# A change to a kernel

A Trainium2 kernel in Tile for eight cores. Each change is traced through the code before it is run; then its result is given, and at the end why.

## The inputs

From the reference program:

~~~python
D_MODEL = 1024
BATCH = 1
SEQ = 1024
DEPTH = 1
DEC_BATCH = 1
DEC_SEQ = 256
PAST_LEN = 128
D_CONV = D_MODEL
CONV_WIDTH = 3
D_MLSTM = D_MODEL
N_MLSTM_HEADS = 4
HEAD_DIM = D_MLSTM // N_MLSTM_HEADS
CHUNK = 128
N_GATE_SLOTS = 4
D_IN = 4 * D_CONV + 5 * D_MLSTM + N_GATE_SLOTS * N_MLSTM_HEADS + 2 * D_MODEL
EPS = 1e-6
NEG_BIG = -1e30
kernel_name = "hybrid_conv_mlstm_bidir_encoder"
_drawn_inputs = setup_float32
def setup_float32(seed: int = 0) -> dict:
    key = jax.random.key(0)
    ks = jax.random.split(key, 20)
    f32 = jnp.float32
    D = D_MODEL
    nrm = lambda k, shape, s: jax.random.normal(k, shape, f32) * s
    forget_base = 3.0 + jnp.linspace(0.0, 3.0, N_MLSTM_HEADS, dtype=f32)
    b_gates = jnp.stack([
        nrm(ks[0], (DEPTH, N_MLSTM_HEADS), 0.1),
        forget_base + nrm(ks[1], (DEPTH, N_MLSTM_HEADS), 0.1),
        nrm(ks[2], (DEPTH, N_MLSTM_HEADS), 0.1),
        forget_base + nrm(ks[3], (DEPTH, N_MLSTM_HEADS), 0.1),
    ], axis=1)
    return {
        "x_prompt": nrm(ks[4], (BATCH, SEQ, D), 1.0),
        "x_sample": nrm(ks[5], (DEC_BATCH, DEC_SEQ, D), 1.0),
        "c_prompt": nrm(ks[6], (BATCH, D), 1.0),
        "c_sample": nrm(ks[7], (DEC_BATCH, D), 1.0),
        "w_ada": nrm(ks[8], (DEPTH, D, 3 * D), 0.1 * D ** -0.5),
        "b_ada": nrm(ks[9], (DEPTH, 3 * D), 0.02),
        "norm_g": 1.0 + nrm(ks[10], (DEPTH, D), 0.02),
        "w_in": nrm(ks[11], (DEPTH, D, D_IN), D ** -0.5),
        "b_gates": b_gates,
        "conv_w": nrm(ks[12], (DEPTH, CONV_WIDTH, D_CONV), CONV_WIDTH ** -0.5),
        "conv_b": nrm(ks[13], (DEPTH, D_CONV), 0.02),
        "mh_norm_g": 1.0 + nrm(ks[14], (DEPTH, D_MLSTM), 0.02),
        "w_proj_conv": nrm(ks[15], (DEPTH, D_CONV, D), D_CONV ** -0.5),
        "w_proj_mlstm": nrm(ks[16], (DEPTH, D_MLSTM, D), D_MLSTM ** -0.5),
        "w_out": nrm(ks[17], (DEPTH, D, D), D ** -0.5),
        "final_norm_g": 1.0 + nrm(ks[18], (D,), 0.02),
    }
def setup_float32(seed=0):
    import zlib
    import numpy as np
    out = dict(_drawn_inputs(seed))
    spreads = {}
    factors = {'b_ada': 6.929,
     'norm_g': 8.0,
     'b_gates': 4.101,
     'conv_b': 172.109,
     'mh_norm_g': 200.0,
     'w_proj_mlstm': 3.117,
     'final_norm_g': 22.149}
    for name, (base, spread) in spreads.items():
        noise = np.random.default_rng([zlib.crc32(name.encode()), seed]).standard_normal(out[name].shape)
        drawn = base * np.exp(spread * noise) if base else spread * noise
        out[name] = jnp.asarray(drawn.astype(out[name].dtype))
    for name, factor in factors.items():
        out[name] = (out[name] * factor).astype(out[name].dtype)
    return out
def setup_inputs():
    return {k: jnp.asarray(v).astype(jnp.bfloat16) for k, v in setup_float32(0).items()}
~~~

## The kernel

This version passes the check below.

~~~python
import numpy as np
import concourse.bass as bass
import concourse.tile as tile
from concourse import mybir
from concourse.replica_groups import get_cc_xor_peer_info
BF = mybir.dt.bfloat16
F16 = mybir.dt.float16
F32 = mybir.dt.float32
ALU = mybir.AluOpType
ACT = mybir.ActivationFunctionType
AX = mybir.AxisListType
EPS = 1e-6
NEG = -1.0e30
NCH = 12
G8 = [list(range(8))]
ALLAX = ("core_a", "core_b", "hbm")
def input_shard_spec():
    return {
        "w_ada": (None, None, ALLAX),
        "b_ada": (None, ALLAX),
    }
def _tables():
    ident = np.eye(128, dtype=np.float32)
    s = np.arange(128)[:, None]
    t = np.arange(128)[None, :]
    mf = np.where(s <= t, 0.0, -NEG).astype(np.float32)
    mb = np.where(s >= t, 0.0, -NEG).astype(np.float32)
    const = np.concatenate([ident, mf, mb, (s <= t).astype(np.float32), (s >= t).astype(np.float32)], axis=1)
    sel = np.zeros((2, 256), np.float32)
    sel[0, :128] = 1.0
    sel[1, 128:] = 1.0
    core = np.zeros((8, 128, 4), np.float32)
    for p in range(8):
        core[p, :, 0] = p % 2
        core[p, :, 1] = 1 - p % 2
        core[p, :, 2] = 16.0 * (p % 2)
        core[p, :, 3] = 16.0 * (1 - p % 2)
    return const, ident.astype(np.float16), sel, core
def kernel(tc, ins, outs):
    nc = tc.nc
    const_np, identh_np, sel_np, core_np = _tables()
    const_d = nc.inline_tensor(const_np, name="const_tab")
    identh_d = nc.inline_tensor(identh_np, name="identh_tab")
    sel_d = nc.inline_tensor(sel_np, name="sel_tab")
    core_d = nc.inline_tensor(core_np, name="core_tab")
    V, S, PE, GP, SP = nc.vector, nc.scalar, nc.tensor, nc.gpsimd, nc.sync
    x_p, x_s = ins["x_prompt"], ins["x_sample"]
    w_in = ins["w_in"]
    COL = dict(cb=0, cc=1024, cx=2048, cz=3072, q=4096, k=5120, v=6144, o=7168, mz=8192)
    GPRE, GMERGE = 9216, 9232
    with (
        tc.sbuf_pool(name="sb", bufs=1) as sb,
        tc.sbuf_pool(name="wk", bufs=2) as wk,
        tc.psum_pool(name="ps", bufs=1) as ps,
    ):
        def pmm(shape, dt=F32, name="mm"):
            return ps.tile(shape, dt, tag="mm", bufs=6, name=name)
        def ptr(shape, dt=F32, name="tr"):
            return ps.tile(shape, dt, tag="tr", bufs=2, name=name)
        ET = mybir.EngineType
        order = tc.manual_schedule(engines={ET.PE, ET.DVE, ET.Activation, ET.SP, ET.Pool})
        order.__enter__()
        wada = sb.tile([128, 8, 384], BF, name="wada", tag="wadagm")
        cT = sb.tile([128, 2, 8], BF, name="cT")
        S.dma_start(out=cT[:, 0, :], in_=ins["c_prompt"][0, :].rearrange("(p j) -> p j", j=8))
        S.dma_start(out=cT[:, 1, :], in_=ins["c_sample"][0, :].rearrange("(p j) -> p j", j=8))
        badar = sb.tile([1, 384], BF, name="badar")
        SP.dma_start(out=badar[:], in_=ins["b_ada"][:, :])
        ng8 = sb.tile([8, 128], BF, name="ng8")
        SP.dma_start(out=ng8[:], in_=ins["norm_g"][0, :].rearrange("(i p) -> i p", p=128))
        SP.dma_start(out=wada[:], in_=ins["w_ada"][0].rearrange("(p j) c -> p j c", j=8))
        identh = sb.tile([128, 128], F16, name="identh")
        SP.dma_start(out=identh[:], in_=identh_d[:, :])
        def pvec(name, src, n, dt=BF):
            t_ = sb.tile([128, n], dt, name=name)
            GP.dma_start(out=t_[:], in_=src)
            return t_
        wg16 = sb.tile([128, 8, 16], BF, name="wg16")
        GP.dma_start(out=wg16[:], in_=w_in[0, :, GPRE:GPRE + 16].rearrange("(k p) c -> p k c", p=128))
        bg = sb.tile([128, 16], BF, name="bg")
        GP.dma_start(out=bg[:], in_=ins["b_gates"].rearrange("o a b -> o (a b)").to_broadcast([128, 16]))
        pid = nc.partition_id()
        hh = pid // 2
        rr = pid % 2
        xt = []
        for tb in range(5):
            t_ = sb.tile([128, 1024], BF, name=f"x{tb}", tag=f"x{tb}")
            src = x_p[0, bass.ds(rr * 512 + tb * 128, 128), :] if tb < 4 else x_s[0, bass.ds(rr * 128, 128), :]
            S.dma_start(out=t_[:], in_=src)
            xt.append(t_)
        S.preload_act_table_set("natural_log_exp_and_others")
        ss = sb.tile([128, 6], F32, name="ss")
        V.memset(ss[:], 1024.0)
        epsc = sb.tile([128, 1], F32, name="epsc")
        V.memset(epsc[:], EPS)
        vt = sb.tile([128, 5, 257], BF, name="vt")
        V.memset(vt[:, :, 256:257], 1.0)
        onesf = sb.tile([128, 128], F32, name="onesf")
        V.memset(onesf[:], 1.0)
        onesr = sb.tile([2, 1], F32, name="onesr")
        V.memset(onesr[:], 1.0)
        onesb = sb.tile([128, 1], BF, name="onesb")
        V.memset(onesb[:], 1.0)
        onesr2 = sb.tile([1, 2], BF, name="onesr2")
        V.memset(onesr2[:], 1.0)
        identb = sb.tile([128, 128], BF, name="identb")
        V.tensor_copy(out=identb[:], in_=identh[:])
        ngb = sb.tile([128, 8], F32, name="ngb")
        hv = V.partition_id() // 2
        pmod = ptr([128, 3, 2], name="pmod")
        png = ptr([128, 8], name="png")
        PE.matmul(png[:], lhsT=ng8[:], rhs=identb[0:8, 0:8], start=True, stop=True)
        V.tensor_copy(out=ngb[:], in_=png[:])
        for i in range(3):
            for j in range(8):
                PE.matmul(pmod[:, i, :], lhsT=wada[:, j, i * 128:(i + 1) * 128], rhs=cT[:, :, j], start=(j == 0), stop=False)
            PE.matmul(pmod[:, i, :], lhsT=badar[:, i * 128:(i + 1) * 128], rhs=onesr2[:], start=False, stop=True)
        mymod = sb.tile([128, 6], F32, name="mymod")
        modi = V.tensor_copy(out=mymod[:].rearrange("p (i c) -> p i c", c=2), in_=pmod[:])
        allmod = sb.tile([128, 8, 6], F32, name="allmod")
        with tc.collective(replica_groups=G8, shared_outs=[allmod[:]], sems=1) as cc:
            cc.remote_dma_broadcast_einops(allmod[:], mymod[:], remote_sem=cc.sems[0], repeat="R p f -> S p R f")
            cc.wait_inc(cc.sems[0], 16, acquire=[allmod[:]])
        def gated(eng, out, in_):
            i_ = eng.dma_start(out=out, in_=in_)
            tc.add_manual_dep(i_.ins, modi.ins.name, mybir.DependencyInfo(mybir.DependencyClass.Sync, mybir.DependencyReason.DATA), reason="after the modulation send")
            return i_
        def wchunk(name):
            return sb.tile([128, 8, 260], BF, name=name, tag="wch", bufs=NCH)
        def wload(name, src, gate_=False):
            t_ = wchunk(name)
            (gated if gate_ else SP.dma_start)(*((SP,) if gate_ else ()), out=t_[:, :, 0:256], in_=src.rearrange("(k p) c -> p k c", p=128))
            return t_
        def wcols(name, off):
            return wload(name, w_in[0, :, bass.ds(hh * 256 + off, 256)], True)
        wvg = wchunk("wvg")
        gated(SP, wvg[:, :, 0:256], w_in[0, :, bass.ds(hh * 256 + COL["v"], 256)].rearrange("(k p) c -> p k c", p=128))
        wkk = wcols("wk", COL["k"])
        xh = sb.tile([2, 1024], BF, name="xh", tag="xhs")
        gated(SP, xh[0:1, :], x_p[0, bass.ds(512 - rr, 1), :])
        gated(SP, xh[1:2, :], x_s[0, bass.ds(128 - rr, 1), :])
        const = sb.tile([128, 640], F32, name="const")
        gated(SP, const[:], const_d[:, :])
        identf = const[:, 0:128]
        ident2 = identf[0:2, 0:2]
        wq = wcols("wq", COL["q"])
        sel = sb.tile([2, 256], F32, name="sel")
        gated(SP, sel[:], sel_d[:, :])
        u01 = sb.tile([128, 4], F32, name="u01")
        gated(SP, u01[:], core_d[bass.ds(pid, 1), :, :].rearrange("o p c -> (o p) c"))
        wmz = wcols("wmz", COL["mz"])
        wo = wcols("wo", COL["o"])
        wcc = wcols("wcc", COL["cc"])
        wcx = wcols("wcx", COL["cx"])
        wcb = wcols("wcb", COL["cb"])
        wcz = wcols("wcz", COL["cz"])
        cw = sb.tile([128, 2, 3], BF, name="cw")
        for i in range(3):
            gated(GP, cw[:, :, i], ins["conv_w"][0, i, bass.ds(hh * 256, 256)].rearrange("(b p) -> p b", p=128))
        cbias = sb.tile([128, 2], BF, name="cbias")
        gated(GP, cbias[:], ins["conv_b"][0, bass.ds(hh * 256, 256)].rearrange("(b p) -> p b", p=128))
        mhg = sb.tile([128, 2], BF, name="mhg")
        gated(GP, mhg[:], ins["mh_norm_g"][0, bass.ds(hh * 256, 256)].rearrange("(b p) -> p b", p=128))
        fgc = sb.tile([128, 8], BF, name="fgc")
        gated(GP, fgc[:], ins["final_norm_g"].rearrange("(i p) -> p i", p=128))
        xo_p = sb.tile([128, 1024], BF, name="xo_p")
        gated(SP, xo_p[:], x_p[0, bass.ds(rr * 512 + hh * 128, 128), :])
        xo_s = sb.tile([32, 1024], BF, name="xo_s")
        gated(SP, xo_s[:], x_s[0, bass.ds(rr * 128 + hh * 32, 32), :])
        wm = [wload(f"wm{i}", w_in[0, :, GMERGE + 256 * i:GMERGE + 256 * (i + 1)]) for i in range(8)]
        wpm = [wload(f"wpm{i}", ins["w_proj_mlstm"][0, :, 256 * i:256 * (i + 1)]) for i in range(4)]
        wpc = [wload(f"wpc{i}", ins["w_proj_conv"][0, :, 256 * i:256 * (i + 1)]) for i in range(4)]
        wou = [wload(f"wou{i}", ins["w_out"][0, :, 256 * i:256 * (i + 1)]) for i in range(4)]
        mhalf = sb.tile([128, 5], F32, name="mhalf")
        GP.memset(mhalf[:], -0.5)
        rstd = sb.tile([128, 6], F32, name="rstd")
        sqj = sb.tile([128, 1024], BF, name="sqj", tag="sqj")
        sqv = sb.tile([128, 1024], BF, name="sqv", tag="u")
        xn = [None] * 6
        hT = sb.tile([128, 8, 642], F16, name="hT")
        pts = [pmm([128, 4, 128], F16, name="pts") for _ in range(2)]
        ptp = [pmm([128, 2, 512], F16, name="ptp") for _ in range(4)]
        def sumsq(tb):
            np_ = 128 if tb < 5 else 2
            xx = xt[tb] if tb < 5 else xh
            if tb in (1, 3):
                V.scalar_tensor_tensor(out=sqv[0:np_, :], in0=xx[:], scalar=1.0, in1=xx[:], op0=ALU.mult, op1=ALU.mult, accum_out=ss[0:np_, tb:tb + 1])
            else:
                S.activation(out=sqj[0:np_, :], in_=xx[:], func=ACT.Square, accum_out=ss[0:np_, tb:tb + 1])
        def normed(g0, g1, dst):
            S.activation(out=rstd[:, g0:g1], in_=ss[:, g0:g1], func=ACT.Ln, scale=1.0 / 1024, bias=epsc[:, 0:1])
            S.activation(out=rstd[:, g0:g1], in_=rstd[:, g0:g1], func=ACT.Exp, scale=-0.5)
            for tb in range(g0, g1):
                np_ = 128 if tb < 5 else 2
                xx = xt[tb] if tb < 5 else xh
                xn[tb] = xx[:].bitcast(F16)
                V.tensor_scalar(out=xn[tb], in0=xx[:], scalar1=rstd[0:np_, tb:tb + 1], scalar2=None, op0=ALU.mult)
                for k in range(8):
                    PE.transpose(dst(tb, k), xn[tb][:, k * 128:(k + 1) * 128], identh[0:np_, 0:np_])
        warm = ptr([128, 512], name="warm")
        def warmup(n):
            for _ in range(n):
                PE.matmul(warm[:], lhsT=identh[:], rhs=xn[0][:, 0:512], start=True, stop=True)
        dstp = lambda tb_, k: ptp[k // 2][:, k % 2, tb_ * 128:(tb_ + 1) * 128]
        sumsq(0)
        sumsq(1)
        normed(0, 2, dstp)
        warmup(2)
        sumsq(2)
        sumsq(3)
        sumsq(4)
        normed(2, 5, lambda tb_, k: dstp(tb_, k) if tb_ < 4 else pts[k // 4][:, k % 4, :])
        warmup(5)
        V.tensor_copy(out=wvg[:, :, 256:260], in_=wg16[:].rearrange("p k (s h) -> p k s h", h=4)[:, :, :, bass.ds(hv, 1)].rearrange("p k s o -> p k (s o)"))
        bg4 = sb.tile([128, 4], F32, name="bg4")
        V.tensor_copy(out=bg4[:], in_=bg[:].rearrange("p (s h) -> p s h", h=4)[:, :, bass.ds(hv, 1)].rearrange("p s o -> p (s o)"))
        modv = allmod[:].rearrange("p r (i c) -> p (r i) c", c=2)
        gs = sb.tile([128, 2, 8], F32, name="gs")
        for c in range(2):
            V.scalar_tensor_tensor(out=gs[:, c, :], in0=modv[:, 8:16, c], scalar=1.0, in1=ngb[:], op0=ALU.add, op1=ALU.mult)
        shp = modv[:, 0:8, :]
        def evict(c, k, a, b, src, on_v):
            if on_v:
                V.tensor_scalar(out=hT[:, k, a:b], in0=src, scalar1=gs[:, c, k:k + 1], scalar2=shp[:, k, c:c + 1], op0=ALU.mult, op1=ALU.add)
            else:
                S.activation(out=hT[:, k, a:b], in_=src, func=ACT.Identity, scale=gs[:, c, k:k + 1], bias=shp[:, k, c:c + 1])
        for k in range(8):
            evict(0, k, 0, 512, ptp[k // 2][:, k % 2, :], k < 4)
        for k in range(8):
            evict(1, k, 512, 640, pts[k // 4][:, k % 4, :], k // 4 == 0)
        gate = sb.tile([128, 2, 8], F32, name="gate")
        V.tensor_copy(out=gate[:].rearrange("p c k -> p k c"), in_=modv[:, 16:24, :])
        hown = sb.tile([128, 8, 160], F16, name="hown")
        gph = GP.partition_id() // 2
        GP.tensor_copy(out=hown[:, :, 0:128], in_=hT[:, :, bass.ds(gph * 128, 128)])
        GP.tensor_copy(out=hown[:, :, 128:160], in_=hT[:, :, bass.ds(gph * 32 + 512, 32)])
        cwf = sb.tile([128, 2, 3], F32, name="cwf")
        V.tensor_scalar(out=cwf[:], in0=cw[:], scalar1=0.5, scalar2=None, op0=ALU.mult)
        cbf = sb.tile([128, 2], F32, name="cbf")
        V.tensor_scalar(out=cbf[:], in0=cbias[:], scalar1=0.5, scalar2=None, op0=ALU.mult)
        mhf = sb.tile([128, 2], F32, name="mhf")
        V.tensor_scalar(out=mhf[:], in0=mhg[:], scalar1=0.25, scalar2=None, op0=ALU.mult)
        fgf = sb.tile([128, 8], F32, name="fgf")
        V.tensor_copy(out=fgf[:], in_=fgc[:])
        ghalf = sb.tile([128, 2, 8], F32, name="ghalf")
        V.tensor_scalar(out=ghalf[:], in0=gate[:], scalar1=0.5, scalar2=None, op0=ALU.mult)
        order.__exit__(None, None, None)
        order = tc.manual_schedule(engines={ET.PE})
        order.__enter__()
        gt = sb.tile([128, 5, 4], F32, name="gt")
        for tb in range(5):
            pv = pmm([128, 260], name="pv")
            for k in range(8):
                PE.matmul(pv[:], lhsT=hT[:, k, tb * 128:(tb + 1) * 128], rhs=wvg[:, k, :], start=(k == 0), stop=(k == 7))
            S.activation(out=vt[:, tb, 0:256], in_=pv[:, 0:256], func=ACT.Copy)
            V.tensor_tensor(out=gt[:, tb, :], in0=pv[:, 256:260], in1=bg4[:], op=ALU.add)
        lf2 = sb.tile([128, 5, 2], F32, name="lf2")
        i2 = sb.tile([128, 5, 2], F32, name="i2")
        g4 = gt[:].rearrange("p t (d s) -> p t d s", s=2)
        V.tensor_copy(out=i2[:], in_=g4[:, :, :, 0])
        nab = wk.tile([128, 5, 2], F32, name="nab")
        fpre = wk.tile([128, 5, 2], F32, name="fpre")
        V.tensor_copy(out=fpre[:], in_=g4[:, :, :, 1])
        V.scalar_tensor_tensor(out=nab[:], in0=fpre[:], scalar=-1.0, in1=fpre[:], op0=ALU.mult, op1=ALU.min)
        S.activation(out=nab[:], in_=nab[:], func=ACT.Exp)
        S.activation(out=nab[:], in_=nab[:], func=ACT.Ln, bias=1.0)
        V.scalar_tensor_tensor(out=lf2[:], in0=fpre[:], scalar=0.0, in1=nab[:], op0=ALU.min, op1=ALU.subtract)
        def proj_T(w_, blk, a, b, p_):
            for k in range(8):
                PE.matmul(p_[:, 0:b - a], lhsT=w_[:, k, blk * 128:(blk + 1) * 128], rhs=hT[:, k, a:b], start=(k == 0), stop=(k == 7))
        CH = ((0, 320), (320, 640))
        zm = sb.tile([128, 2, 640], BF, name="zm", tag="x4")
        NST = 2 * 2 * 257 + 2
        NT = 80
        mystate = sb.tile([128, NST], F16, name="mystate")
        pst_t = sb.tile([128, NST], F16, name="pst_t")
        yc = sb.tile([128, 4, 2, 160], BF, name="yc")
        ym = sb.tile([128, 4, 2, 160], BF, name="ym")
        yck = sb.tile([128, 4, 2, 160], BF, name="yck")
        ymk = sb.tile([128, 4, 2, 160], BF, name="ymk")
        oalls = [sb.tile([NT, 8, 1024], BF, name=f"oall{pc}") for pc in range(2)]
        ccm = tc.collective(replica_groups=G8, shared_outs=[t_[:] for t_ in (pst_t, yck, ymk, *oalls)], sems=5)
        cc = ccm.__enter__()
        def peer_of(core, x, node):
            return get_cc_xor_peer_info(core, x, node_id_4=node)
        def exchange(sem, sends, dst):
            for arm in tc.SwitchCoreId(engines=[ET.Pool], n=128):
                rank = arm.logical % 8
                total = 0
                for x, o_, i_ in sends:
                    peer = peer_of(arm.logical, x, arm.node_id_4)
                    o_ = o_(rank) if callable(o_) else o_
                    i_ = i_(rank ^ x) if callable(i_) else i_
                    cc.remote_dma(o_, i_, remote_sem=cc.sems[sem], pid=peer.peer_pid, routing_id=peer.peer_routing_id, dma_engine_mask=peer.peer_dma_mask)
                    total += peer_of(arm.logical ^ x, x, arm.node_id_4).peer_dma_mask.bit_count()
                cc.wait_inc(cc.sems[sem], total, acquire=[dst[:]])
        def gates_block(blk):
            for a, b in CH:
                pz = pmm([128, 320], name="pz")
                proj_T(wmz, blk, a, b, pz)
                tz = wk.tile([128, 320], F32, name="tz", tag="tz")
                S.activation(out=tz[:], in_=pz[:], func=ACT.Tanh, scale=0.5)
                V.scalar_tensor_tensor(out=tz[:], in0=tz[:], scalar=1.0, in1=pz[:], op0=ALU.add, op1=ALU.mult)
                po = pmm([128, 320], name="po")
                proj_T(wo, blk, a, b, po)
                to = wk.tile([128, 320], F32, name="to", tag="yb")
                S.activation(out=to[:], in_=po[:], func=ACT.Tanh, scale=0.5)
                V.scalar_tensor_tensor(out=zm[:, blk, a:b], in0=to[:], scalar=1.0, in1=tz[:], op0=ALU.add, op1=ALU.mult)
        def conv_u(blk):
            u = sb.tile([128, 644], F32, name=f"u{blk}", tag="u")
            for a, b in ((0, 321), (321, 642)):
                pc = pmm([128, 321], name="pc")
                proj_T(wcc, blk, a, b, pc)
                ccs = wk.tile([128, 321], F32, name="ccs")
                S.activation(out=ccs[:], in_=pc[:], func=ACT.Copy)
                px = pmm([128, 321], name="px")
                proj_T(wcx, blk, a, b, px)
                if a == 0:
                    V.tensor_tensor(out=u[:, 1:322], in0=ccs[:], in1=px[:], op=ALU.mult)
                else:
                    V.tensor_tensor(out=u[:, 322:513], in0=ccs[:, 0:191], in1=px[:, 0:191], op=ALU.mult)
                    V.tensor_tensor(out=u[:, 515:643], in0=ccs[:, 191:319], in1=px[:, 191:319], op=ALU.mult)
                    hv2 = wk.tile([128, 2], F32, name="hv2")
                    V.tensor_tensor(out=hv2[:], in0=ccs[:, 319:321], in1=px[:, 319:321], op=ALU.mult)
                    V.tensor_scalar(out=u[:, 0:1], in0=hv2[:, 0:1], scalar1=u01[:, 0:1], scalar2=None, op0=ALU.mult)
                    V.tensor_scalar(out=u[:, 513:514], in0=hv2[:, 0:1], scalar1=u01[:, 1:2], scalar2=None, op0=ALU.mult)
                    V.tensor_scalar(out=u[:, 514:515], in0=hv2[:, 1:2], scalar1=u01[:, 0:1], scalar2=None, op0=ALU.mult)
                    V.tensor_scalar(out=u[:, 643:644], in0=hv2[:, 1:2], scalar1=u01[:, 1:2], scalar2=None, op0=ALU.mult)
            y = sb.tile([128, 642], F32, name=f"yconv{blk}")
            S.activation(out=y[:], in_=u[:, 0:642], func=ACT.Identity, scale=cwf[:, blk, 0:1], bias=cbf[:, blk:blk + 1])
            V.scalar_tensor_tensor(out=y[:], in0=u[:, 1:643], scalar=cwf[:, blk, 1:2], in1=y[:], op0=ALU.mult, op1=ALU.add)
            V.scalar_tensor_tensor(out=y[:], in0=u[:, 2:644], scalar=cwf[:, blk, 2:3], in1=y[:], op0=ALU.mult, op1=ALU.add)
            return y
        def conv_y(blk, y, mid=None):
            for n_, (a, b, ya) in enumerate(((0, 512, 0), (512, 640, 514))):
                if mid is not None and n_:
                    mid(0)
                n = b - a
                pb = pmm([128, 512], name="pb")
                proj_T(wcb, blk, a, b, pb)
                yb = wk.tile([128, 512], F32, name="yb", tag="yb")
                V.tensor_tensor(out=yb[:, 0:n], in0=y[:, ya:ya + n], in1=pb[:, 0:n], op=ALU.mult)
                pz = pmm([128, 512], name="pcz")
                proj_T(wcz, blk, a, b, pz)
                tz = wk.tile([128, 512], F32, name="tcz", tag="tz")
                S.activation(out=tz[:, 0:n], in_=pz[:, 0:n], func=ACT.Tanh, scale=0.5)
                V.scalar_tensor_tensor(out=tz[:, 0:n], in0=tz[:, 0:n], scalar=1.0, in1=pz[:, 0:n], op0=ALU.add, op1=ALU.mult)
                dst = yc[:, :, blk, 0:128] if a == 0 else yc[:, :, blk, 128:160]
                V.tensor_tensor(out=dst, in0=yb[:, 0:n].rearrange("p (h t) -> p h t", h=4), in1=tz[:, 0:n].rearrange("p (h t) -> p h t", h=4), op=ALU.mult)
        kT = sb.tile([128, 2, 640], F16, name="kT")
        qT = sb.tile([128, 2, 640], F16, name="qT")
        ib = sb.tile([128, 5, 2], F32, name="ib")
        bcol = sb.tile([128, 5, 2], F32, name="bcol")
        mcol = sb.tile([128, 5, 2], F32, name="mcol")
        bL = sb.tile([128, 2, 2], F32, name="bL")
        Gd = [sb.tile([2, 640], F32, name=f"Gd{d}") for d in range(2)]
        Gbc = [sb.tile([128, 640], F32, name=f"Gbc{d}", tag=f"x{2+d}") for d in range(2)]
        g_d = nc.dram_tensor("g_rows", [2, 640], F32, kind="Internal")
        E_ = sb.tile([2, 2, 2], F32, name="E_")
        SEQ = ((0, 512), (512, 640))
        def halo():
            pth = ptr([128, 8, 2], F16, name="pth")
            sumsq(5)
            normed(5, 6, lambda tb_, k: pth[:, k, :])
            for c in range(2):
                hal = wk.tile([128, 8], F32, name="hal")
                V.tensor_tensor(out=hal[:], in0=pth[:, :, c], in1=gs[:, c, :], op=ALU.mult)
                V.tensor_tensor(out=hT[:, :, 640 + c], in0=hal[:], in1=shp[:, :, c], op=ALU.add)
        def cums():
            pb = ptr([128, 2, 5], name="pb")
            for d in range(2):
                PE.matmul(pb[:, d, :], lhsT=const[:, 384 + 128 * d:512 + 128 * d], rhs=lf2[:, :, d], start=True, stop=False)
                for j_ in (1, 2, 3):
                    o_, r_ = (pb[:, d, j_:4], lf2[:, 0:4 - j_, d]) if d == 0 else (pb[:, d, 0:4 - j_], lf2[:, j_:4, d])
                    PE.matmul(o_, lhsT=onesf[:], rhs=r_, start=False, stop=(j_ == 3))
            pL = ptr([128, 2, 2], name="pL")
            for tb in range(5):
                PE.matmul(pL[:, tb // 4, :], lhsT=onesf[:], rhs=lf2[:, tb, :], start=(tb in (0, 4)), stop=(tb in (3, 4)))
            V.tensor_tensor(out=ib[:].rearrange("p t d -> p d t"), in0=i2[:].rearrange("p t d -> p d t"), in1=pb[:], op=ALU.subtract)
            V.tensor_copy(out=bcol[:].rearrange("p t d -> p d t"), in_=pb[:])
            V.tensor_copy(out=bL[:], in_=pL[:])
        def rows():
            for si, (a, b) in enumerate(SEQ):
                pr = ptr([2, b - a], name=f"prow{si}")
                for tb in ((0, 1, 2, 3), (4,))[si]:
                    PE.transpose(pr[:, tb % 4 * 128:tb % 4 * 128 + 128], ib[:, tb, :], identf)
                for d in range(2):
                    o_, r_ = Gd[d][:, a:b], pr[:]
                    if d:
                        o_, r_ = o_[:, ::-1], r_[:, ::-1]
                    V.tensor_tensor_scan(out=o_, data0=onesr[:].to_broadcast([2, b - a]), data1=r_, initial=NEG, op0=ALU.mult, op1=ALU.max)
            for d in range(2):
                e_ = Gd[0][:, 511:640:128] if d == 0 else Gd[1][:, 0:513:512]
                V.tensor_scalar(out=E_[:, :, d], in0=e_, scalar1=sel[:, 128 * d:128 * d + 1], scalar2=None, op0=ALU.mult)
            for d in range(2):
                GP.dma_start(out=g_d[d:d + 1, :], in_=Gd[d][d:d + 1, :])
            for d in range(2):
                GP.dma_start(out=Gbc[d][:], in_=g_d[d:d + 1, :].to_broadcast([128, 640]))
        mEb = sb.tile([128, 2], BF, name="mEb")
        wst = sb.tile([128, 5], F32, name="wst")
        def endm():
            pE = ptr([128, 2, 2], name="pE")
            PE.matmul(pE[:], lhsT=onesf[0:2, :], rhs=E_[:].rearrange("p s d -> p (s d)"), start=True, stop=True)
            mE = sb.tile([128, 2, 2], F32, name="mE")
            V.tensor_tensor(out=mE[:], in0=pE[:], in1=bL[:], op=ALU.add)
            V.tensor_tensor(out=mE[:], in0=mE[:], in1=bL[:], op=ALU.max)
            mEs = sb.tile([128, 2], F32, name="mEs")
            V.tensor_scalar(out=mEs[:], in0=mE[:, :, 0], scalar1=u01[:, 1:2], scalar2=None, op0=ALU.mult)
            V.scalar_tensor_tensor(out=mEs[:], in0=mE[:, :, 1], scalar=u01[:, 0:1], in1=mEs[:], op0=ALU.mult, op1=ALU.add)
            V.tensor_copy(out=mEb[:], in_=mEs[:])
            bLs = sb.tile([128, 2], F32, name="bLs")
            V.tensor_scalar(out=bLs[:], in0=bL[:, :, 0], scalar1=u01[:, 1:2], scalar2=None, op0=ALU.mult)
            V.scalar_tensor_tensor(out=bLs[:], in0=bL[:, :, 1], scalar=u01[:, 0:1], in1=bLs[:], op0=ALU.mult, op1=ALU.add)
            V.tensor_tensor(out=bLs[:], in0=bLs[:], in1=mEb[:], op=ALU.subtract)
            ibs = sb.tile([128, 5], F32, name="ibs")
            V.tensor_scalar(out=ibs[:], in0=ib[:, :, 0], scalar1=u01[:, 1:2], scalar2=None, op0=ALU.mult)
            V.scalar_tensor_tensor(out=ibs[:], in0=ib[:, :, 1], scalar=u01[:, 0:1], in1=ibs[:], op0=ALU.mult, op1=ALU.add)
            S.activation(out=wst[:, 0:4], in_=ibs[:, 0:4], func=ACT.Exp, bias=bLs[:, 0:1])
            S.activation(out=wst[:, 4:5], in_=ibs[:, 4:5], func=ACT.Exp, bias=bLs[:, 1:2])
        def gcols():
            pgc = ptr([128, 5, 2, 2], name="pgc")
            for tb in range(5):
                for d in range(2):
                    PE.transpose(pgc[:, tb, d, :], Gd[d][:, tb * 128:(tb + 1) * 128], ident2)
            for d in range(2):
                V.tensor_tensor(out=mcol[:, :, d], in0=pgc[:, :, d, d], in1=bcol[:, :, d], op=ALU.add)
        def proj_k(blk, n_):
            a, b = CH[n_]
            p_ = pmm([128, 320], name="pk")
            proj_T(wkk, blk, a, b, p_)
            S.activation(out=kT[:, blk, a:b], in_=p_[:], func=ACT.Copy, scale=1.0 / 16)
        def proj_q(blk, n_):
            a, b = CH[n_]
            p_ = pmm([128, 320], name="pq")
            proj_T(wq, blk, a, b, p_)
            S.activation(out=qT[:, blk, a:b], in_=p_[:], func=ACT.Copy)
        proj_k(0, 0)
        proj_k(0, 1)
        proj_k(1, 0)
        cums()
        proj_k(1, 1)
        proj_q(0, 0)
        rows()
        proj_q(0, 1)
        proj_q(1, 0)
        proj_q(1, 1)
        kt = sb.tile([128, 5, 256], F16, name="kt", tag="x0")
        vw = sb.tile([128, 5, 257], F16, name="vw", tag="x1")
        for tb in range(5):
            pk_ = ptr([128, 2, 128], F16, name="pkt")
            for blk in range(2):
                PE.transpose(pk_[:, blk, :], kT[:, blk, tb * 128:(tb + 1) * 128], identh[:])
            V.tensor_copy(out=kt[:, tb, :], in_=pk_[:].rearrange("p b c -> p (b c)"))
        endm()
        gates_block(0)
        for tb in range(5):
            V.tensor_scalar(out=vw[:, tb, :], in0=vt[:, tb, :], scalar1=wst[:, tb:tb + 1], scalar2=None, op0=ALU.mult)
        for si, tbs in enumerate(((0, 1, 2, 3), (4,))):
            for blk in range(2):
                pst = pmm([128, 257], name="pst")
                for n_, tb in enumerate(tbs):
                    PE.matmul(pst[:], lhsT=kt[:, tb, blk * 128:(blk + 1) * 128], rhs=vw[:, tb, :], start=(n_ == 0), stop=(n_ == len(tbs) - 1))
                o_ = (si * 2 + blk) * 257
                S.activation(out=mystate[:, o_:o_ + 257], in_=pst[:], func=ACT.Copy, scale=1.0 / 16)
        V.tensor_copy(out=mystate[:, NST - 2:NST].bitcast(BF), in_=mEb[:])
        exchange(0, [(1, pst_t[:], mystate[:])], pst_t)
        gcols()
        halo()
        Wd = {}
        for sj in range(5):
            pS = pmm([128, 512], name="pS")
            a, b = (0, 512) if sj < 4 else (512, 640)
            for blk in range(2):
                PE.matmul(pS[:, 0:b - a], lhsT=kT[:, blk, sj * 128:(sj + 1) * 128], rhs=qT[:, blk, a:b], start=(blk == 0), stop=(blk == 1))
            for d in range(2):
                if sj == 4:
                    lo, hi = 512, 640
                elif d == 0:
                    lo, hi = sj * 128, 512
                else:
                    lo, hi = 0, (sj + 1) * 128
                D = sb.tile([128, hi - lo], BF, name=f"D{sj}_{d}")
                dg = wk.tile([128, 128], F32, name="dg", bufs=3)
                dlo = sj * 128
                V.tensor_tensor(out=dg[:], in0=Gbc[d][:, dlo:dlo + 128], in1=const[:, 128 * (1 + d):128 * (2 + d)], op=ALU.add)
                S.activation(out=D[:, dlo - lo:dlo - lo + 128], in_=dg[:], func=ACT.Exp, scale=-1.0, bias=ib[:, sj, d:d + 1])
                if d == 0 and hi > dlo + 128:
                    S.activation(out=D[:, 128:hi - lo], in_=Gbc[d][:, dlo + 128:hi], func=ACT.Exp, scale=-1.0, bias=ib[:, sj, d:d + 1])
                if d == 1 and dlo > lo:
                    S.activation(out=D[:, 0:dlo - lo], in_=Gbc[d][:, lo:dlo], func=ACT.Exp, scale=-1.0, bias=ib[:, sj, d:d + 1])
                W_ = D
                V.tensor_tensor(out=W_[:], in0=pS[:, lo - a:hi - a], in1=D[:], op=ALU.mult)
                Wd[sj, d] = (W_, lo)
        gates_block(1)
        y0 = conv_u(0)
        conv_y(0, y0)
        mrec = sb.tile([128, 2], F32, name="mrec")
        V.tensor_copy(out=mrec[:], in_=pst_t[:, NST - 2:NST].bitcast(BF))
        mt = sb.tile([128, 2, 5], F32, name="mt")
        fac = sb.tile([128, 2, 5], F32, name="fac")
        pfac = sb.tile([128, 2, 5], F32, name="pfac")
        emm = sb.tile([128, 2, 5], F32, name="emm")
        for d in range(2):
            mp = sb.tile([128, 2], F32, name=f"mp{d}")
            V.tensor_scalar(out=mp[:], in0=mrec[:], scalar1=u01[:, d:d + 1], scalar2=None, op0=ALU.mult)
            bp = sb.tile([128, 5], F32, name=f"bp{d}")
            V.tensor_scalar(out=bp[:, 0:4], in0=bcol[:, 0:4, d], scalar1=mp[:, 0:1], scalar2=None, op0=ALU.add)
            V.tensor_scalar(out=bp[:, 4:5], in0=bcol[:, 4:5, d], scalar1=mp[:, 1:2], scalar2=None, op0=ALU.add)
            V.tensor_tensor(out=mt[:, d, :], in0=mcol[:, :, d], in1=bp[:], op=ALU.max)
            V.tensor_tensor(out=fac[:, d, :], in0=mcol[:, :, d], in1=mt[:, d, :], op=ALU.subtract)
            V.tensor_tensor(out=pfac[:, d, :], in0=bp[:], in1=mt[:, d, :], op=ALU.subtract)
        S.activation(out=fac[:], in_=fac[:], func=ACT.Exp)
        S.activation(out=pfac[:], in_=pfac[:], func=ACT.Exp)
        S.activation(out=emm[:], in_=mt[:], func=ACT.Exp, scale=-1.0)
        for d in range(2):
            V.tensor_scalar(out=pfac[:, d, :], in0=pfac[:, d, :], scalar1=u01[:, 2 + d:3 + d], scalar2=None, op0=ALU.mult)
        pden = ptr([128, 5, 3], name="pden")
        def fbp(tb, c0, c1, oF, oB, oP):
            for d, o_ in ((0, oF), (1, oB)):
                js = [4] if tb == 4 else [j for j in range(4) if (j <= tb if d == 0 else j >= tb)]
                for n_, j in enumerate(js):
                    W_, lo = Wd[j, d]
                    PE.matmul(o_, lhsT=W_[:, tb * 128 - lo:(tb + 1) * 128 - lo], rhs=vt[:, j, c0:c1], start=(n_ == 0), stop=(n_ == len(js) - 1))
            for blk in range(2):
                b_ = ((0 if tb < 4 else 1) * 2 + blk) * 257
                PE.matmul(oP, lhsT=qT[:, blk, tb * 128:(tb + 1) * 128], rhs=pst_t[:, b_ + c0:b_ + c1], start=(blk == 0), stop=(blk == 1))
        for tb in range(5):
            fbp(tb, 256, 257, pden[:, tb, 0:1], pden[:, tb, 1:2], pden[:, tb, 2:3])
        dsb = sb.tile([128, 3, 5], F32, name="dsb")
        V.tensor_copy(out=dsb[:].rearrange("p x t -> p t x"), in_=pden[:])
        dn = sb.tile([128, 2, 5], F32, name="dn")
        rd = sb.tile([128, 2, 5], F32, name="rd")
        cf = sb.tile([128, 3, 5], F32, name="cf")
        V.tensor_tensor(out=dn[:], in0=dsb[:, 0:2, :], in1=fac[:], op=ALU.mult)
        V.tensor_tensor(out=rd[:], in0=dsb[:, 2:3, :].to_broadcast([128, 2, 5]), in1=pfac[:], op=ALU.mult)
        V.tensor_tensor(out=dn[:], in0=dn[:], in1=rd[:], op=ALU.add)
        V.scalar_tensor_tensor(out=rd[:], in0=dn[:], scalar=-1.0, in1=emm[:], op0=ALU.mult, op1=ALU.max)
        V.tensor_tensor(out=dn[:], in0=dn[:], in1=rd[:], op=ALU.max)
        V.reciprocal(out=rd[:], in_=dn[:])
        V.tensor_tensor(out=cf[:, 0:2, :], in0=rd[:], in1=fac[:], op=ALU.mult)
        V.tensor_tensor(out=rd[:], in0=rd[:], in1=pfac[:], op=ALU.mult)
        V.tensor_tensor(out=cf[:, 2, :], in0=rd[:, 0, :], in1=rd[:, 1, :], op=ALU.add)
        hss = sb.tile([128, 5], F32, name="hss")
        hms = []
        for tb in range(5):
            pFB = pmm([128, 2, 256], name="pFB")
            pP = pmm([128, 256], name="pP")
            fbp(tb, 0, 256, pFB[:, 0, :], pFB[:, 1, :], pP[:])
            hm = sb.tile([128, 256], F32, name=f"hm{tb}")
            S.activation(out=hm[:], in_=pFB[:, 0, :], func=ACT.Copy, scale=cf[:, 0, tb:tb + 1])
            V.scalar_tensor_tensor(out=hm[:], in0=pFB[:, 1, :], scalar=cf[:, 1, tb:tb + 1], in1=hm[:], op0=ALU.mult, op1=ALU.add)
            V.scalar_tensor_tensor(out=hm[:], in0=pP[:], scalar=cf[:, 2, tb:tb + 1], in1=hm[:], op0=ALU.mult, op1=ALU.add)
            hj = wk.tile([128, 256], F32, name="hj")
            S.activation(out=hj[:], in_=hm[:], func=ACT.Square, accum_out=hss[:, tb:tb + 1])
            hms.append(hm)
        y1 = conv_u(1)
        hrs = sb.tile([128, 5], F32, name="hrs")
        V.tensor_scalar(out=hss[:], in0=hss[:], scalar1=1.0 / 256, scalar2=EPS, op0=ALU.mult, op1=ALU.add)
        GP.tensor_tensor(out=hrs[:], in0=hss[:], in1=mhalf[:], op=ALU.pow)
        def ym_part(tb):
            hb = wk.tile([128, 256], BF, name="hb")
            S.activation(out=hb[:], in_=hms[tb][:], func=ACT.Copy, scale=hrs[:, tb:tb + 1])
            pt = ptr([128, 2, 128], BF, name="pht")
            for blk in range(2):
                PE.transpose(pt[:, blk, :], hb[:, blk * 128:(blk + 1) * 128], identb[:])
                if tb < 4:
                    V.scalar_tensor_tensor(out=ym[:, tb, blk, 0:128], in0=pt[:, blk, :], scalar=mhf[:, blk:blk + 1], in1=zm[:, blk, tb * 128:(tb + 1) * 128], op0=ALU.mult, op1=ALU.mult)
                else:
                    V.scalar_tensor_tensor(out=ym[:, :, blk, 128:160], in0=pt[:, blk, :].rearrange("p (h t) -> p h t", h=4), scalar=mhf[:, blk:blk + 1], in1=zm[:, blk, 512:640].rearrange("p (h t) -> p h t", h=4), op0=ALU.mult, op1=ALU.mult)
        conv_y(1, y1, lambda n_: ym_part(n_))
        ym_part(1)
        xoT = sb.tile([128, 8, 160], BF, name="xoT", tag="r0b")
        for k2 in range(2):
            pxo = pmm([128, 4, 160], BF, name="pxo")
            for k in range(4):
                kk = k2 * 4 + k
                PE.transpose(pxo[:, k, 0:128], xo_p[:, kk * 128:(kk + 1) * 128], identb[:])
                PE.transpose(pxo[:, k, 128:160], xo_s[:, kk * 128:(kk + 1) * 128], identb[0:32, 0:32])
            S.activation(out=xoT[:, k2 * 4:k2 * 4 + 4, :], in_=pxo[:], func=ACT.Copy)
        def a2a(sem, y_, yk):
            exchange(sem, [(2 * d_, (lambda k: yk[:, k // 2]), (lambda k: y_[:, k // 2])) for d_ in (1, 2, 3, 0)], yk)
        a2a(1, yc, yck)
        ym_part(2)
        gm = sb.tile([128, 16, 160], BF, name="gm", tag="wadagm")
        for m0 in range(0, 16, 3):
            if m0 == 3:
                ym_part(3)
            if m0 == 6:
                ym_part(4)
                a2a(2, ym, ymk)
            nm = min(3, 16 - m0)
            pg = pmm([128, 3, 160], name="pg")
            for m in range(nm):
                for k in range(8):
                    PE.matmul(pg[:, m, :], lhsT=wm[(m0 + m) // 2][:, k, (m0 + m) % 2 * 128:(m0 + m) % 2 * 128 + 128], rhs=hown[:, k, :], start=(k == 0), stop=(k == 7))
            S.activation(out=gm[:, m0:m0 + nm, :], in_=pg[:, 0:nm, :], func=ACT.Tanh, scale=0.5)
        tc.keep_in_program_order(S.preload_act_table_set("natural_log_exp_and_others"))
        dp = outs[0][0].rearrange("(r h p) d -> p h r d", r=2, h=4)
        ds_ = outs[1][0].rearrange("(r h p) d -> p h r d", r=2, h=4)
        def merge(pc):
            ts = slice(pc * NT, (pc + 1) * NT)
            mg = sb.tile([128, 8, NT], BF, name=f"mg{pc}", tag=f"r{2 + pc}")
            for m0 in (0, 4):
                acc = wk.tile([128, 4, NT], F32, name="acc", tag="tz")
                acc2 = wk.tile([128, 4, NT], F32, name="acc2", tag="yb")
                for y_, w_, g0, dst in ((yck, wpc, 0, acc2), (ymk, wpm, 8, acc)):
                    pp = pmm([128, 4, NT], name="pp")
                    for m in range(4):
                        for k in range(8):
                            PE.matmul(pp[:, m, :], lhsT=w_[(m0 + m) // 2][:, k, (m0 + m) % 2 * 128:(m0 + m) % 2 * 128 + 128], rhs=y_[:, k // 2, k % 2, ts], start=(k == 0), stop=(k == 7))
                    V.scalar_tensor_tensor(out=dst[:], in0=gm[:, g0 + m0:g0 + m0 + 4, ts], scalar=1.0, in1=pp[:], op0=ALU.add, op1=ALU.mult)
                V.tensor_tensor(out=mg[:, m0:m0 + 4, :], in0=acc[:], in1=acc2[:], op=ALU.add)
            return mg
        def project(pc, mg):
            ptO = [pmm([NT, 512], BF, name="ptO") for _ in range(2)]
            pss = ptr([NT, 1], name="pss")
            stats = []
            def tail_pe(m):
                sq, rfg = stats[m]
                PE.matmul(pss[:], lhsT=sq[:], rhs=onesb[:], start=(m == 0), stop=(m == 7))
                PE.transpose(ptO[m // 4][:, (m % 4) * 128:(m % 4) * 128 + 128], rfg[:], identb[:])
            for m in range(8):
                po = pmm([128, NT], name="pout")
                for k in range(8):
                    PE.matmul(po[:], lhsT=wou[m // 2][:, k, (m % 2) * 128:(m % 2) * 128 + 128], rhs=mg[:, k, :], start=(k == 0), stop=(k == 7))
                res = wk.tile([128, NT], F32, name="res", bufs=4)
                for c, a, b in (((0, 0, 80),) if pc == 0 else ((0, 0, 48), (1, 48, 80))):
                    V.scalar_tensor_tensor(out=res[:, a:b], in0=po[:, a:b], scalar=ghalf[:, c, m:m + 1], in1=xoT[:, m, pc * NT + a:pc * NT + b], op0=ALU.mult, op1=ALU.add)
                sq = wk.tile([128, NT], BF, name="sq", bufs=4)
                S.activation(out=sq[:], in_=res[:], func=ACT.Square)
                rfg = wk.tile([128, NT], BF, name="rfg", bufs=4)
                if m % 2 == 0:
                    S.activation(out=rfg[:], in_=res[:], func=ACT.Copy, scale=fgf[:, m:m + 1])
                else:
                    V.tensor_scalar(out=rfg[:], in0=res[:], scalar1=fgf[:, m:m + 1], scalar2=None, op0=ALU.mult)
                stats.append((sq, rfg))
                if m > 1:
                    tail_pe(m - 2)
            tail_pe(6)
            tail_pe(7)
            frr = sb.tile([NT, 1], F32, name=f"frr{pc}")
            S.activation(out=frr[:], in_=pss[:], func=ACT.Ln, scale=1.0 / 1024, bias=epsc[0:NT, 0:1])
            S.activation(out=frr[:], in_=frr[:], func=ACT.Exp, scale=-0.5)
            ob = sb.tile([NT, 1024], BF, name=f"ob{pc}")
            V.tensor_scalar(out=ob[:, 0:512], in0=ptO[0][:], scalar1=frr[:, 0:1], scalar2=None, op0=ALU.mult)
            S.activation(out=ob[:, 512:1024], in_=ptO[1][:], func=ACT.Copy, scale=frr[:, 0:1])
            return ob
        def gather(cc, pc, ob):
            oall = oalls[pc]
            ov = oall[:].rearrange("p (h r) d -> p h r d", r=2)
            segs = ((dp, 0, 80, 0),) if pc == 0 else ((dp, 80, 128, 0), (ds_, 0, 32, 48))
            for arm in tc.SwitchCoreId(engines=[ET.Pool, ET.SP] + ([ET.Activation] if pc else []), n=128):
                rank = arm.logical % 8
                if rank:
                    peer = get_cc_xor_peer_info(arm.logical, rank, node_id_4=arm.node_id_4)
                    cc.remote_dma(oall[:, rank], ob[:], remote_sem=cc.sems[3 + pc], pid=peer.peer_pid, routing_id=peer.peer_routing_id, dma_engine_mask=peer.peer_dma_mask)
                else:
                    total = sum(get_cc_xor_peer_info(arm.logical + q, q, node_id_4=arm.node_id_4).peer_dma_mask.bit_count() for q in range(1, 8))
                    cc.wait_inc(cc.sems[3 + pc], total, acquire=[oall[:]])
                    for d_, a, b, p0 in segs:
                        SP.dma_start(out=d_[a:b, 0, 0, :], in_=ob[p0:p0 + b - a, :])
                    for d_, a, b, p0 in segs:
                        SP.dma_start(out=d_[a:b, 1:4, 0, :], in_=ov[p0:p0 + b - a, 1:4, 0, :])
                        (S if pc else SP).dma_start(out=d_[a:b, :, 1, :], in_=ov[p0:p0 + b - a, :, 1, :])
        mgs = [merge(0), merge(1)]
        for pc in range(2):
            gather(cc, pc, project(pc, mgs[pc]))
        ccm.__exit__(None, None, None)
        order.__exit__(None, None, None)
~~~

## The check

Each version is built for the chip and then run in the instruction-level simulator with its race detector on. The run must end, and the outputs must be finite and agree with the reference within bounds. A version can fail by a data race, a semaphore race, a deadlock, NaN or inf, wrong values, a read of memory that it has not written, or a refusal by the build. The simulator fills memory that was never written with NaN and refuses most reads of bytes that still belong to an earlier tile. Tile gives a tile its slot at its first write; tiles of one tag take their slots in the order in which the code first writes them, while other ready work may be reordered; a deadlock over slots is found when the kernel is built. The race detector takes semaphore waits and drains, with what follows from them, as order. Queue order serves between TensorE's matmuls and transposes, except in the row-tile case below; on another engine it does not order a compute instruction's write after an earlier compute instruction's read, whatever the distance. It also counts as data races, when nothing orders them, two engines on one PSUM bank and 32-partition quadrant, reads included; two matmuls from different row tiles of one tiling mode into one bank and quadrant; and two Pool instructions in which different Q7 cores both read or both write the same 16 partitions, the cores being counted from each operand's start partition. A wait on an engine's compute instruction covers its earlier compute instructions. Most reads of SBUF or PSUM bytes last written under another tensor's name are refused, padding included.

## Change 1, to the kernel above

~~~diff
--- before.py
+++ after.py
@@ -208,8 +208,9 @@
         warmup(2)
         sumsq(2)
         sumsq(3)
+        normed(2, 4, dstp)
         sumsq(4)
-        normed(2, 5, lambda tb_, k: dstp(tb_, k) if tb_ < 4 else pts[k // 4][:, k % 4, :])
+        normed(4, 5, lambda tb_, k: pts[k // 4][:, k % 4, :])
         warmup(5)
         V.tensor_copy(out=wvg[:, :, 256:260], in_=wg16[:].rearrange("p k (s h) -> p k s h", h=4)[:, :, :, bass.ds(hv, 1)].rearrange("p k s o -> p k (s o)"))
         bg4 = sb.tile([128, 4], F32, name="bg4")
@@ -306,15 +307,19 @@
                 to = wk.tile([128, 320], F32, name="to", tag="yb")
                 S.activation(out=to[:], in_=po[:], func=ACT.Tanh, scale=0.5)
                 V.scalar_tensor_tensor(out=zm[:, blk, a:b], in0=to[:], scalar=1.0, in1=tz[:], op0=ALU.add, op1=ALU.mult)
-        def conv_u(blk):
+        def conv_u(blk, mid=None):
             u = sb.tile([128, 644], F32, name=f"u{blk}", tag="u")
             for a, b in ((0, 321), (321, 642)):
                 pc = pmm([128, 321], name="pc")
                 proj_T(wcc, blk, a, b, pc)
                 ccs = wk.tile([128, 321], F32, name="ccs")
                 S.activation(out=ccs[:], in_=pc[:], func=ACT.Copy)
+                if mid is not None:
+                    mid(0 if a == 0 else 2)
                 px = pmm([128, 321], name="px")
                 proj_T(wcx, blk, a, b, px)
+                if mid is not None:
+                    mid(1 if a == 0 else 3)
                 if a == 0:
                     V.tensor_tensor(out=u[:, 1:322], in0=ccs[:], in1=px[:], op=ALU.mult)
                 else:
@@ -367,18 +372,27 @@
                 V.tensor_tensor(out=hal[:], in0=pth[:, :, c], in1=gs[:, c, :], op=ALU.mult)
                 V.tensor_tensor(out=hT[:, :, 640 + c], in0=hal[:], in1=shp[:, :, c], op=ALU.add)
         def cums():
+            lfd = lf2[:].rearrange("p t d -> p d t")
             pb = ptr([128, 2, 5], name="pb")
             for d in range(2):
-                PE.matmul(pb[:, d, :], lhsT=const[:, 384 + 128 * d:512 + 128 * d], rhs=lf2[:, :, d], start=True, stop=False)
-                for j_ in (1, 2, 3):
-                    o_, r_ = (pb[:, d, j_:4], lf2[:, 0:4 - j_, d]) if d == 0 else (pb[:, d, 0:4 - j_], lf2[:, j_:4, d])
-                    PE.matmul(o_, lhsT=onesf[:], rhs=r_, start=False, stop=(j_ == 3))
-            pL = ptr([128, 2, 2], name="pL")
-            for tb in range(5):
-                PE.matmul(pL[:, tb // 4, :], lhsT=onesf[:], rhs=lf2[:, tb, :], start=(tb in (0, 4)), stop=(tb in (3, 4)))
-            V.tensor_tensor(out=ib[:].rearrange("p t d -> p d t"), in0=i2[:].rearrange("p t d -> p d t"), in1=pb[:], op=ALU.subtract)
-            V.tensor_copy(out=bcol[:].rearrange("p t d -> p d t"), in_=pb[:])
-            V.tensor_copy(out=bL[:], in_=pL[:])
+                PE.matmul(pb[:, d, :], lhsT=const[:, 384 + 128 * d:512 + 128 * d], rhs=lfd[:, d, :], start=True, stop=True)
+            pT = ptr([128, 2, 5], name="pT")
+            PE.matmul(pT[:], lhsT=onesf[:], rhs=lfd, start=True, stop=True)
+            cum = sb.tile([128, 2, 5], F32, name="cum")
+            for d in range(2):
+                o_, r_ = cum[:, d, 0:4], pT[:, d, 0:4]
+                if d:
+                    o_, r_ = o_[:, ::-1], r_[:, ::-1]
+                V.tensor_tensor_scan(out=o_, data0=onesf[:, 0:4], data1=r_, initial=0.0, op0=ALU.mult, op1=ALU.add)
+            V.tensor_copy(out=cum[:, :, 4], in_=pT[:, :, 4])
+            exc = sb.tile([128, 2, 5], F32, name="exc")
+            V.tensor_tensor(out=exc[:], in0=cum[:], in1=pT[:], op=ALU.subtract)
+            bv = bcol[:].rearrange("p t d -> p d t")
+            V.tensor_tensor(out=bv, in0=exc[:], in1=pb[:], op=ALU.add)
+            V.tensor_tensor(out=ib[:], in0=i2[:], in1=bcol[:], op=ALU.subtract)
+            for d in range(2):
+                V.tensor_copy(out=bL[:, 0, d:d + 1], in_=cum[:, d, 3 * (1 - d):3 * (1 - d) + 1])
+            V.tensor_copy(out=bL[:, 1, :], in_=cum[:, :, 4])
         def rows():
             for si, (a, b) in enumerate(SEQ):
                 pr = ptr([2, b - a], name=f"prow{si}")
@@ -492,8 +506,6 @@
                 V.tensor_tensor(out=W_[:], in0=pS[:, lo - a:hi - a], in1=D[:], op=ALU.mult)
                 Wd[sj, d] = (W_, lo)
         gates_block(1)
-        y0 = conv_u(0)
-        conv_y(0, y0)
         mrec = sb.tile([128, 2], F32, name="mrec")
         V.tensor_copy(out=mrec[:], in_=pst_t[:, NST - 2:NST].bitcast(BF))
         mt = sb.tile([128, 2, 5], F32, name="mt")
@@ -514,6 +526,7 @@
         S.activation(out=emm[:], in_=mt[:], func=ACT.Exp, scale=-1.0)
         for d in range(2):
             V.tensor_scalar(out=pfac[:, d, :], in0=pfac[:, d, :], scalar1=u01[:, 2 + d:3 + d], scalar2=None, op0=ALU.mult)
+        y0 = conv_u(0)
         pden = ptr([128, 5, 3], name="pden")
         def fbp(tb, c0, c1, oF, oB, oP):
             for d, o_ in ((0, oF), (1, oB)):
@@ -553,7 +566,6 @@
             hj = wk.tile([128, 256], F32, name="hj")
             S.activation(out=hj[:], in_=hm[:], func=ACT.Square, accum_out=hss[:, tb:tb + 1])
             hms.append(hm)
-        y1 = conv_u(1)
         hrs = sb.tile([128, 5], F32, name="hrs")
         V.tensor_scalar(out=hss[:], in0=hss[:], scalar1=1.0 / 256, scalar2=EPS, op0=ALU.mult, op1=ALU.add)
         GP.tensor_tensor(out=hrs[:], in0=hss[:], in1=mhalf[:], op=ALU.pow)
@@ -567,8 +579,14 @@
                     V.scalar_tensor_tensor(out=ym[:, tb, blk, 0:128], in0=pt[:, blk, :], scalar=mhf[:, blk:blk + 1], in1=zm[:, blk, tb * 128:(tb + 1) * 128], op0=ALU.mult, op1=ALU.mult)
                 else:
                     V.scalar_tensor_tensor(out=ym[:, :, blk, 128:160], in0=pt[:, blk, :].rearrange("p (h t) -> p h t", h=4), scalar=mhf[:, blk:blk + 1], in1=zm[:, blk, 512:640].rearrange("p (h t) -> p h t", h=4), op0=ALU.mult, op1=ALU.mult)
-        conv_y(1, y1, lambda n_: ym_part(n_))
-        ym_part(1)
+        def a2a(sem, y_, yk):
+            exchange(sem, [(2 * d_, (lambda k: yk[:, k // 2]), (lambda k: y_[:, k // 2])) for d_ in (1, 2, 3, 0)], yk)
+        conv_y(0, y0)
+        y1 = conv_u(1, ym_part)
+        ym_part(4)
+        a2a(1, ym, ymk)
+        conv_y(1, y1)
+        a2a(2, yc, yck)
         xoT = sb.tile([128, 8, 160], BF, name="xoT", tag="r0b")
         for k2 in range(2):
             pxo = pmm([128, 4, 160], BF, name="pxo")
@@ -577,17 +595,8 @@
                 PE.transpose(pxo[:, k, 0:128], xo_p[:, kk * 128:(kk + 1) * 128], identb[:])
                 PE.transpose(pxo[:, k, 128:160], xo_s[:, kk * 128:(kk + 1) * 128], identb[0:32, 0:32])
             S.activation(out=xoT[:, k2 * 4:k2 * 4 + 4, :], in_=pxo[:], func=ACT.Copy)
-        def a2a(sem, y_, yk):
-            exchange(sem, [(2 * d_, (lambda k: yk[:, k // 2]), (lambda k: y_[:, k // 2])) for d_ in (1, 2, 3, 0)], yk)
-        a2a(1, yc, yck)
-        ym_part(2)
         gm = sb.tile([128, 16, 160], BF, name="gm", tag="wadagm")
         for m0 in range(0, 16, 3):
-            if m0 == 3:
-                ym_part(3)
-            if m0 == 6:
-                ym_part(4)
-                a2a(2, ym, ymk)
             nm = min(3, 16 - m0)
             pg = pmm([128, 3, 160], name="pg")
             for m in range(nm):
@@ -603,7 +612,7 @@
             for m0 in (0, 4):
                 acc = wk.tile([128, 4, NT], F32, name="acc", tag="tz")
                 acc2 = wk.tile([128, 4, NT], F32, name="acc2", tag="yb")
-                for y_, w_, g0, dst in ((yck, wpc, 0, acc2), (ymk, wpm, 8, acc)):
+                for y_, w_, g0, dst in ((ymk, wpm, 8, acc), (yck, wpc, 0, acc2)):
                     pp = pmm([128, 4, NT], name="pp")
                     for m in range(4):
                         for k in range(8):
~~~

### Trace

1. The hunks, in order.
 - Prologue: `normed(2, 5, ...)` becomes `normed(2, 4, dstp)`, `sumsq(4)`, `normed(4, 5, ...)`. It touches `ss`, `rstd`, `xn`, `ptp`, `pts`.
 - `conv_u` gains `mid`, called after the `ccs` copy and after the `px` projection.
 - `cums` is rewritten: `pb` without accumulation, a new `pT` (tag `tr`), new `cum` and `exc`, then `bcol`, `ib`, `bL`.
 - `conv_u(0)` moves after `pfac`, and `conv_y(0, y0)` moves after the head loop.
 - `conv_u(1)` now hosts `ym_part(0..3)`. `ym_part(4)` follows, then `a2a(1, ym, ymk)`, `conv_y(1, y1)` and `a2a(2, yc, yck)`.
 - The `gm` loop loses its three inserts.
 - `merge` takes `ymk` before `yck`.

2. Prologue. All five engines are in manual order here. Could a cycle arise?
 - ACT runs Square for tb 2, then Ln and Exp on columns 2:4, then Square for tb 4, then Ln and Exp on column 4.
 - DVE runs `sumsq(3)`, then scales tb 2 and 3, then tb 4.
 - ACT's Ln waits for DVE's `accum_out` into column 3, and DVE's scaling waits for ACT's Exp. Neither waits on a later instruction of the other.
 - The tb 4 square reads `xt[4]`, which is overwritten through the F16 bitcast only in `normed(4, 5)`.
 - PE writes `ptp` for tb 2 and 3, then `pts[k // 4][:, k % 4, :]`: k=0 goes to pts[0] slot 0, k=4 to pts[1] slot 0, k=7 to pts[1] slot 3. `evict` reads the same indices. Four `ptp` plus two `pts` fill the six `mm` slots, as required. No cycle is found.

3. `cums`, matmul shapes. `lfd` is `lf2` viewed as [128, 2, 5].
 - `pb[:, d, :]` takes [128, 5], and `pT[:]` takes [128, 2, 5] from `rhs=lfd`; all are fp32.
 - Two start=True groups share the `pb` bank, so does the second spoil the first? By the Trainium skill's PSUM page, `first_mm` clears the bits and not the data. The d=0 group is already complete with one matmul, so its values stay.

4. `cums`, arithmetic. The scan multiplies state by ones and adds `data1`, from 0.0.
 - d=0: with totals T0..T3, `cum[0]`=T0 and `cum[3]`=T0+T1+T2+T3. `exc` at t=0 is 0, at t=2 is T0+T1, at t=3 is T0+T1+T2. The old code added to column t those same earlier totals through shifts 1 to 3.
 - d=1: both views are reversed, so `cum[3]`=T3 and `cum[0]`=T0+...+T3. `exc[1]`=T2+T3, which matches the old `pb[:, d, 0:4 - j_]` with `lf2[:, j_:4]`.
 - Column 4: `cum` copies T4, so `exc` is 0 and `bcol` is the local sum alone, as before.
 - `bL`: 3*(1-d) gives column 3 for d=0 and column 0 for d=1, both whole-sequence totals. `bL[:, 1, :]` is T4 per direction.
 - `ib` = `i2` − `bcol`, both in t,d order. The values match apart from fp32 rounding.

5. `cums`, legality and definedness.
 - The scan has `onesf[:, 0:4]` in SBUF and `data1` in PSUM: one PSUM tensor input, shapes [128, 4] each. `exc` and `bv` likewise have one input in each memory.
 - Is any byte of `cum` unwritten before `exc` reads it? Columns 0:4 come from two scans and column 4 from the copy, for both d. All ten are covered.
 - `pb` and `pT` are separate tiles in the two `tr` slots. Their readers are DVE instructions after the PE writes, and Tile draws those dependences. `prow0` later needs a `tr` slot, freed by the `exc` and `bv` reads, which need nothing from PE beyond these matmuls. The two new tiles add 80 bytes per partition, a small growth.

6. `conv_u(0)` moved. It reads `hT[:, :, 640:642]`, which `halo()` writes before it. `u0` takes tag `u` after `sqv`, and its last reads are the three `y` instructions inside `conv_u`. `y0` is in `yconv0`, its own tag, so holding it until `conv_y(0)` costs no rotating slot.
 Its evictions now follow the `mrec` reads of `pst_t` in the code. Could a core block its own peer? `exchange(0)` sends `mystate`, which is produced before all of this, so no.

7. `conv_u(1, ym_part)`.
 - For a=0 the calls are `mid(0)`, `mid(1)`; for a=321, `mid(2)`, `mid(3)`; then `ym_part(4)`. Every tb appears once.
 - `ym_part` reads `hms[tb]`, `hrs`, `zm` and `mhf`. `hrs` is computed before the call, and both `zm` blocks are written by the earlier `gates_block` calls.
 - Could PE stall over slots? With `pc` or `px` held, `ym_part` needs only a `tr` slot, and `pden` has gone after the `dsb` copy. The `pht` readers are DVE and do not need `px`. The `u1` first write waits for `u0`, whose readers precede it and await only finished work.

8. Exchanges. Is `ym` complete at `a2a(1, ym, ymk)`? `ym[:, tb, blk, 0:128]` comes from tb 0..3 and `[:, :, blk, 128:160]` from tb 4. `yc` is completed by `conv_y` of block 0 and block 1 before `a2a(2, yc, yck)`.
 Each call keeps its own semaphore, 1 or 2, so no wait can be met by the other's increments. Every core runs the same swap, so senders and waiters agree. Both destinations stay in `shared_outs`. The Pool `pow` for `hrs` lies upstream of `ym`, so a blocked Pool wait does not hold back its own sources.

9. Weight slots. Twelve `wch` slots serve 29 tiles.
 - The first nine plus wm0..2 fill them; wm3..7 follow `wvg`, `wk`, `wq`, `wmz`, `wo`; wpm0..3 follow `wcc`, `wcx`, `wcb`, `wcz`.
 - The last uses of these four are in `conv_u(1)` and `conv_y(1)`, both before the `gm` loop on PE. wpc and wou then follow wm0..7, freed in `gm`.
 - No load is needed by PE before the slot ahead of it can be released.

10. `merge`. `acc` (tag `tz`) is now written before `acc2` (tag `yb`). They are different tags, so their order inside each tag is unchanged. The pairs remain `ymk`/`wpm`/g0=8 and `yck`/`wpc`/g0=0, and the sum commutes.

11. Weighing. No hunk leaves an unclosed fault. The riskiest new access is the reversed scan of `pT` into `cum`, closed by `V.tensor_copy(out=cum[:, :, 4], in_=pT[:, :, 4])` and by the index 3*(1-d). The remaining doubt is slot scheduling in the reordered middle. The forecast is a pass.

Verdict before the run: it passes the check (chance of passing: 88 in 100).

### Result

The version passed the check.

## Why change 1 passed

A near version failed with a data race:

~~~text
concourse.bass_interp.WorkerRaceCondition: Worker process crashed during simulation: 1 (exit code 1), 2 (exit code 1), 3 (exit code 1), 4 (exit code 1), 5 (exit code 1), 6 (exit code 1), 7 (exit code 1), 8 (exit code 1)
Worker 1 raised bass_rust.RaceCondition: Multi-core race on yck_466: prior op issued by core 0, current op issued by core 0 (detected on core 0)
WRITE(yck_466) without proper synchronization with prior op WRITE(yck_466) that updates collective_3_88 to 16, but this WRITE only waited on collective_3_88 >= 0.
[cut]
~~~

From that version to this one:

~~~diff
--- before.py
+++ after.py
@@ -596,7 +596,4 @@
                 PE.transpose(pxo[:, k, 128:160], xo_s[:, kk * 128:(kk + 1) * 128], identb[0:32, 0:32])
             S.activation(out=xoT[:, k2 * 4:k2 * 4 + 4, :], in_=pxo[:], func=ACT.Copy)
-        def a2a(sem, y_, yk):
-            exchange(sem, [(2 * d_, (lambda k: yk[:, k // 2]), (lambda k: y_[:, k // 2])) for d_ in (1, 2, 3, 0)], yk)
-        a2a(1, yc, yck)
         gm = sb.tile([128, 16, 160], BF, name="gm", tag="wadagm")
         for m0 in range(0, 16, 3):
~~~

The exchange block could most easily have broken: `yck` must be filled by one exchange only. In this version `a2a(2, yc, yck)` is the sole write of `yck`, and `a2a(1, ym, ymk)` is the sole use of index 1. What keeps it right is the removal of the old `def a2a` and `a2a(1, yc, yck)` below the `xoT` loop.

The near version still had those three lines after the new calls, so `yc` was pushed into `yck` a second time. The message names two `WRITE(yck_466)`, both issued by core 0 and detected on core 0. The prior one raises `collective_3_88` to 16, and the later one "only waited on collective_3_88 >= 0". The pair is likely the `d_ = 0` self-send of each exchange, since core 0 issues both writes and is also where the race is detected. The deciding rule comes from the message: a second write to the same bytes of one buffer must be ordered after the first one, for example by a wait for its completion count. By default `cc.wait_inc` executes nothing and holds no engine, so the first exchange's wait does not stall Pool before the second exchange's sends.

The near version also put both `ym` and `yc` on index 1; the message does not report that. The passing version has neither repetition.

On a chip. No chip run of this version is shown, and a pass in the simulator leaves that open.

The trace in hindsight. Step 8 came closest, with "Each call keeps its own semaphore, 1 or 2". It did not count the exchanges into each destination or mention that the old `a2a(1, yc, yck)` had to go, and step 1 omits that removal, listing only the `gm` loop's "three inserts". Step 11 put the largest risk in the scan instead.

Step 7's "needs only a `tr` slot" leaves out `hb`, which takes one of two `wk` slots; the readers of `hb` are PE transposes of earlier `ym_part` calls, so no stall follows.

Imprecise in step 8: "a blocked Pool wait does not hold back its own sources". `cc.wait_inc` is called without `block_collective=True`, so the call itself is no Pool wait; later accesses of the acquired buffer wait.

Step 6's "in `yconv0`, its own tag" rests on an unprinted tag rule; the order `conv_y(0, y0)` before `conv_u(1, ym_part)` covers a shared tag too.

Recounted: 9 + 8 + 4 + 4 + 4 = 29 weight tiles; `cum` and `exc` take 2 × 10 × 4 = 80 bytes per partition before slot padding. The pass settles the slot-scheduling doubt under the check.

To carry over. When a change moves a cross-core exchange earlier, check that the old call is gone. Count the exchanges that write each destination and use each semaphore index, because a repeated push is not ordered by the first one's `cc.wait_inc`.
